# A change to a kernel

A Trainium2 kernel in raw Bass. Each change is traced through the code before it is run; then its result is given, and at the end why.

## The inputs

From the reference program:

~~~python
D_MODEL = 1024
BATCH = 1
SEQ = 512
DEPTH = 2
D_MIX = 1024
DA_HEADS = 4
DA_HEAD_DIM = 64
DA_V_DIM = 2 * DA_HEAD_DIM
DA_QK = DA_HEADS * 2 * DA_HEAD_DIM
DA_WIDTH = DA_HEADS * DA_V_DIM
HG_HEADS = 4
HG_K_DIM = 128
HG_V_DIM = 128
HG_K = HG_HEADS * HG_K_DIM
HG_WIDTH = HG_HEADS * HG_V_DIM
IN_SIZES = (DA_QK, DA_QK, DA_WIDTH, HG_K, HG_K, HG_K, HG_WIDTH, HG_WIDTH)
D_IN = DA_QK * 2 + DA_WIDTH + HG_K * 3 + HG_WIDTH * 2
D_FF = 2816
CONV_WIDTH = 3
ROPE_THETA = 10000.0
Q_BLOCK = 128
CHUNK = 64
EPS = 1e-6
EXP_CLAMP = 30.0
kernel_name = "hybrid_diffattn_hgrn2_convglu_encoder"
_drawn_inputs = setup_inputs
def setup_inputs(seed: int = 0) -> dict:
    key = jax.random.key(seed)
    ks = jax.random.split(key, 24)
    f32 = jnp.float32
    nrm = lambda k, shape, scale: jax.random.normal(k, shape, f32) * scale
    gain = lambda k, shape: 1.0 + 0.02 * jax.random.normal(k, shape, f32)
    x = jax.random.normal(ks[0], (BATCH, SEQ, D_MODEL), f32)
    offsets = jax.random.randint(ks[1], (BATCH, 1), 0, 1024, dtype=jnp.int32)
    positions = (jnp.arange(SEQ, dtype=jnp.int32)[None, :] + offsets).astype(jnp.int32)
    return {
        "x": x,
        "positions": positions,
        "mix_norm_g": gain(ks[2], (DEPTH, D_MODEL)),
        "w_in": nrm(ks[3], (DEPTH, D_MODEL, D_IN), D_MODEL ** -0.5),
        "q_norm_g": gain(ks[4], (DEPTH, DA_HEAD_DIM)),
        "k_norm_g": gain(ks[5], (DEPTH, DA_HEAD_DIM)),
        "lam_q1": nrm(ks[6], (DEPTH, DA_HEAD_DIM), 0.1),
        "lam_k1": nrm(ks[7], (DEPTH, DA_HEAD_DIM), 0.1),
        "lam_q2": nrm(ks[8], (DEPTH, DA_HEAD_DIM), 0.1),
        "lam_k2": nrm(ks[9], (DEPTH, DA_HEAD_DIM), 0.1),
        "diff_out_g": gain(ks[10], (DEPTH, DA_V_DIM)),
        "hg_lb_logits": nrm(ks[11], (DEPTH, 2, HG_K), 0.5),
        "hg_out_g": gain(ks[12], (DEPTH, HG_V_DIM)),
        "w_out": nrm(ks[13], (DEPTH, D_MIX, D_MODEL), D_MIX ** -0.5),
        "ffn_norm_g": gain(ks[14], (DEPTH, D_MODEL)),
        "w_up": nrm(ks[15], (DEPTH, D_MODEL, 2 * D_FF), D_MODEL ** -0.5),
        "conv_w": nrm(ks[16], (DEPTH, CONV_WIDTH, 2 * D_FF), CONV_WIDTH ** -0.5),
        "conv_b": nrm(ks[17], (DEPTH, 2 * D_FF), 0.02),
        "w_down": nrm(ks[18], (DEPTH, D_FF, D_MODEL), D_FF ** -0.5),
    }
def setup_inputs(seed=0):
    import zlib
    import numpy as np
    out = dict(_drawn_inputs(seed))
    spreads = {}
    factors = {'q_norm_g': 4.876,
     'k_norm_g': 4.176,
     'lam_q2': 5.402,
     'diff_out_g': 3.582,
     'hg_out_g': 5.563,
     'ffn_norm_g': 2.987,
     'conv_b': 3.035}
    for name, (base, spread) in spreads.items():
        noise = np.random.default_rng([zlib.crc32(name.encode()), seed]).standard_normal(out[name].shape)
        drawn = base * np.exp(spread * noise) if base else spread * noise
        out[name] = __import__('jax').numpy.asarray(drawn.astype(out[name].dtype))
    for name, factor in factors.items():
        out[name] = (out[name] * factor).astype(out[name].dtype)
    return out
~~~

## The kernel

This version passes the check below. Parts that the changes do not touch are left out, as marked.

~~~python
from contextlib import ExitStack
import numpy as np
import concourse.bass as bass
from concourse import mybir
F32 = mybir.dt.float32
F32R = mybir.dt.float32r
I32 = mybir.dt.int32
U8 = mybir.dt.uint8
ALU = mybir.AluOpType
ACT = mybir.ActivationFunctionType
AX = mybir.AxisListType
P = 128
D = 1024
S = 512
DEPTH = 2
HEADS = 4
HD = 64
DFF = 2816
EPS = 1e-6
KT = D // P
TT = S // P
FT = DFF // P
UNIT = KT * P
N_IN, N_OUT, N_UP, N_DOWN = 32, 8, 2 * FT, FT
U_OUT = N_IN
U_UP = U_OUT + N_OUT
U_DOWN = U_UP + N_UP
UNITS = U_DOWN + N_DOWN
U_ZF, U_ZB, U_HQ, U_HI, U_DQ, U_DK, U_DV, U_HG = range(0, 32, 4)
LEVELS = 11
ITEMS = 2 * (LEVELS + 1)
STEPS = 16
HEAD_ORDER = [("hg", 0), ("hg", 1), ("da", 0), ("da", 1), ("hg", 2), ("hg", 3), ("da", 2), ("da", 3)]
AHEAD = 8
# ... lines 35 to 58 left out
ORDER = schedule()
C_IDENT = 0
C_MEAN_D = C_IDENT + P
C_MEAN_H = C_MEAN_D + P
C_ROT = C_MEAN_H + P
C_FREQ = C_ROT + P
C_LAM = C_FREQ + 1
C_OML = C_LAM + DEPTH
C_EPS = C_OML + DEPTH
C_LN8 = C_EPS + 1
NC = C_LN8 + 1
R_MIXG, R_FFNG, R_QG, R_KG, R_DAG, R_HGG = 0, 8, 16, 17, 18, 19
R_LAM = 20
R_CONV = 24
NR = R_CONV + 8 * (FT + 2)
class Chain:
    def __init__(self, eng, sem, base=0):
        self.eng, self.sem, self.base, self.n = eng, sem, base, 0
    def __call__(self, ins):
        ins.then_inc(self.sem, 1)
        self.n += 1
        self.eng.wait_ge(self.sem, self.base + self.n)
def build(nc, xT, wts, cst, msk, par, lbl, pos, outT):
    ctx = ExitStack()
    mix = ExitStack()
    ffn = ExitStack()
    def sb(name, shape, dt=F32, scope=ctx):
        return scope.enter_context(nc.sbuf_tensor(name, shape, dt))
    def sem(name):
        s = ctx.enter_context(nc.semaphore(name))
        layer_sems.append(s)
        return s
    layer_sems = []
    with ctx:
        x = sb("x", [P, KT, S])
        hH = sb("hH", [P, KT, S], F32R)
        hL = sb("hL", [P, KT, S], F32R)
        raw = sb("raw", [P, 2, UNIT])
        wH = sb("wH", [P, 2, UNIT], F32R)
        wL = sb("wL", [P, 2, UNIT], F32R)
        C = sb("C", [P, NC])
        M = sb("M", [P, 7 * P], U8)
        R = sb("R", [P, NR])
        rms = sb("rms", [P, S])
        sq = sb("sq", [P, 2, S])
# ... lines 104 to 113 left out
        bank = [ctx.enter_context(nc.psum_tensor(f"bank{i}", [P, S], F32)) for i in range(8)]
        KK = sb("KK", [P, 2, HEADS * S], F32, mix)
        QQ = sb("QQ", [P, 2, HEADS * S], F32, mix)
        T = sb("T", [P, 2, HEADS * S], F32, mix)
        A = sb("A", [P, 2, TT, S], F32, mix)
        HI = sb("HI", [P, TT, S], F32, mix)
        V = sb("V", [P, TT, S], F32, mix)
        QK = sb("QK", [P, 8, S], F32, mix)
        E = sb("E", [P, 2, S], F32, mix)
# ... lines 123 to 125 left out
        W = sb("W", [P, S], F32, mix)
# ... lines 127 to 141 left out
        par_in = sem("par_in")
        pos_in = sem("pos_in")
        raw_in = [sem("raw_in0"), sem("raw_in1")]
        w_high = sem("w_high")
        w_split = sem("w_split")
        w_used = sem("w_used")
# ... lines 148 to 151 left out
        x_upd = sem("x_upd")
        sq_ready = sem("sq_ready")
        sq_used = sem("sq_used")
        rms_ln = sem("rms_ln")
        rms_ready = sem("rms_ready")
        hH_ready = sem("hH_ready")
        hL_ready = sem("hL_ready")
# ... lines 159 to 205 left out
        wd_done = sem("wd_done")
        dve_own = sem("dve_own")
        dve_ffn = sem("dve_ffn")
        pre_in = ctx.enter_context(nc.semaphore("pre_in"))
        pre_dve = ctx.enter_context(nc.semaphore("pre_dve"))
        pre_act = ctx.enter_context(nc.semaphore("pre_act"))
        x_in = [ctx.enter_context(nc.semaphore(f"x_in{k}")) for k in range(KT)]
        out_done = ctx.enter_context(nc.semaphore("out_done"))
        def cst_at(c, n=P):
            return C[:, c:c + n]
        def blocks(v, h):
            return v.rearrange("p (n two h) -> p n two h", two=2, h=h)
        def head(t, plane, hd, i=0, n=TT):
            return t[:, plane, hd * S + i * P:hd * S + (i + n) * P]
        def diag(r):
            return bass.AP(tensor=A[:].tensor, offset=r * TT * S, ap=[[2 * TT * S, P], [S + P, TT], [1, P]])
        def gs(hd):
            return T[:, hd // 2, (hd % 2) * 2 * S + S:(hd % 2) * 2 * S + 2 * S]
        def totals(pair, h):
            if h == 1:
                return T[:, :, pair * 2 * S:(pair + 1) * 2 * S]
            if h == 2:
                return wT[:].rearrange("p a k q -> p a (k q)")
            at = pair * 2 * S + S - 4 * S // h
            return T[:, :, at:at + 2 * S // h]
        def token_head(u):
            if U_HI < u <= U_DQ:
                return u - 1 - U_HI
            if U_DV < u <= U_HG:
                return u - 1 - U_DV + 4
            return None
        def score_bank(a, c):
            return bank[(2 if a > AHEAD and a % 2 else 4) + c]
        def scores_after(n):
            return [a for a in ((n + 1,) if n < AHEAD else (n + 1, n + 2) if n == AHEAD else (n + 2,)) if a < STEPS]
        def crossing(t, hd, i, h, left, n=1):
            side = HEADS * S * (1 if left == 0 else -1)
            return bass.AP(tensor=t[:].tensor, offset=left * HEADS * S + hd * S + i * P,
                           ap=[[2 * HEADS * S, P], [2 * h, n * P // (2 * h)], [side + h, 2], [1, h]])
        def out_head(p):
            kind, hd = HEAD_ORDER[p]
            return head(QQ, 0, hd) if kind == "hg" else QK[:, hd, :]
        lraw, le, lp = sm[:, 0:2, :], sm[:, 2:4, :], sm[:, 4:6, :]
        lmax, lsum = sm[:, 6, :], sm[:, 7, :]
        msk32 = KK[:, 0, 0:7 * P].bitcast(I32)
        with nc.Block() as block:
            @block.sync
            def _(sp_):
                for k in range(KT):
                    sp_.dma_start(x[:, k, :], xT[:, k, :]).then_inc(x_in[k], 16)
                sp_.dma_start(msk32, msk).then_inc(pre_in, 16)
                sp_.wait_ge(pre_in, 48)
            @block.vector
            def _(dve):
                ch = Chain(dve, pre_dve)
                dve.wait_ge(pre_in, 48)
                ch(dve.tensor_copy(lmax, lraw[:, 0, :]))
                for l in range(1, DEPTH):
                    ch(dve.tensor_tensor(lmax, lmax, lraw[:, l, :], ALU.max))
                for l in range(DEPTH):
                    ch(dve.tensor_tensor(le[:, l, :], lraw[:, l, :], lmax, ALU.subtract))
                dve.wait_ge(pre_act, 1)
                ch(dve.tensor_copy(lsum, le[:, 0, :]))
                for l in range(1, DEPTH):
                    ch(dve.tensor_tensor(lsum, lsum, le[:, l, :], ALU.add))
                ch(dve.reciprocal(lsum, lsum))
                for l in range(DEPTH):
                    ch(dve.tensor_tensor(lp[:, l, :], le[:, l, :], lsum, ALU.mult))
                ch(dve.tensor_copy(lmax, lp[:, 0, :]))
                for l in range(DEPTH):
                    if l:
                        ch(dve.tensor_tensor(lmax, lmax, lp[:, l, :], ALU.add))
                    ch(dve.tensor_tensor(lball[:, l, :], lmax, lp[:, 0, :], ALU.subtract))
                    ch(dve.tensor_scalar(lball[:, l, :], lball[:, l, :], 0.0, 1.0 - 1e-4, ALU.max, ALU.min))
                ch(dve.tensor_copy(M[:], msk32))
            @block.scalar
            def _(act):
                act.dma_start(lraw, lbl).then_inc(pre_in, 16)
                act.dma_start(C[:], cst).then_inc(pre_in, 16)
                act.wait_ge(pre_dve, 2 * DEPTH)
                act.activation(le, le, ACT.Exp).then_inc(pre_act, 1)
        with nc.Fori(0, DEPTH) as layer:
            with nc.Block() as block:
                @block.sync
                def _(sp_):
                    sp_.dma_start(R[:], par[bass.ds(layer, 1)].rearrange("a p n -> (a p) n")).then_inc(par_in, 16)
                    def load(s, row):
                        sp_.dma_start(raw[:, s, :], wts[bass.ds(row, 1)].rearrange("a p n -> (a p) n"))\
                           .then_inc(raw_in[s], 16)
                    for s in range(2):
                        load(s, layer * UNITS + s)
                    sp_.dma_start(posi, pos).then_inc(pos_in, 16)
                    with sp_.Fori(1, UNITS // 2) as j:
                        for s in range(2):
                            row = layer * UNITS + j * 2 + s
                            sp_.wait_ge(w_split, j * 2 + s - 1)
                            load(s, row)
                @block.gpsimd
                def _(pool):
                    def split(u, s):
                        pool.wait_ge(w_high, u + 1)
                        pool.tensor_tensor(wL[:, s, :], raw[:, s, :], wH[:, s, :].bitcast(F32), ALU.subtract)\
                            .then_inc(w_split, 1)
                    def split_now(u):
                        if u < UNITS:
                            split(u, u % 2)
                    def grow(pair, lv):
                        h = 2 ** (lv - 1)
                        tot = totals(pair, h)
                        pool.wait_ge(lv_mm, 22 * pair + 2 * lv + 2)
                        pool.wait_ge(hg_q, 10 * pair + lv + 1)
                        if pair + lv > 1:
                            pool.wait_ge(hg_k, 8 * pair + lv - 1)
                        if lv == 2:
                            pool.wait_ge(tot_ready, 7 * pair + 1)
                        if 1 < h < 128:
                            for d in range(2):
                                w = tot[:, d, :].rearrange("p (n two) -> p n two", two=2)
                                nxt = pool.tensor_tensor(totals(pair, 2 * h)[:, d, :], w[:, :, 0], w[:, :, 1], ALU.mult)
                            nxt.then_inc(tot_ready, 1)
                        n = S // h
                        for half in range(2):
                            v = blocks(KK[:, half, pair * 2 * S:(pair + 1) * 2 * S], h)[:, :, half, :]
                            w = tot[:, half, :].rearrange("p (n two o) -> p n two o", two=2, o=1)[:, :, 1 - half, :]
                            last = pool.tensor_tensor(v, v, w.to_broadcast([P, n, h]), ALU.mult)
                        last.then_inc(hg_k, 1)
                    def square(p):
                        kind, hd = HEAD_ORDER[p]
                        pool.wait_ge(*((oh_ready, hd + 1) if kind == "hg" else (od_ready, hd + 1)))
                        if p >= 2:
                            pool.wait_ge(o_sum, p - 1)
                        pool.tensor_tensor(sq[:, p % 2, :], out_head(p), out_head(p), ALU.mult).then_inc(o_sq, 1)
                    def post(p):
                        t = tmp[:, p % 2, :]
                        pool.wait_ge(y_ready, p + 1)
                        pool.tensor_scalar(hH[:, p, :], t, 1.0, 1.0, ALU.mult, ALU.mult).then_inc(yH_ready, 1)
                        pool.wait_ge(yH_ready, p + 1)
                        pool.tensor_tensor(hL[:, p, :], t, hH[:, p, :].bitcast(F32), ALU.subtract).then_inc(yL_ready, 1)
                    for kind, n in ORDER:
                        if kind == "unit":
                            if n == 0:
                                split_now(0)
                                split_now(1)
                            split_now(n + 2)
                        elif kind == "item":
                            pair, lv = divmod(n, LEVELS + 1)
                            if 1 <= lv <= 8:
                                grow(pair, lv)
                            if n == ITEMS - 1:
                                square(0)
                                square(1)
                        elif kind == "post":
                            post(n)
                            if n + 2 < 8:
                                square(n + 2)
                    with pool.Fori(N_IN // 2 + 1, UNITS // 2) as j:
                        for s in range(2):
                            split(j * 2 + s, s)
                @block.tensor
                def _(pe):
                    def triple(out, s, a, rhs_h, rhs_l, first, last):
                        pe.matmul(out, wH[:, s, a:a + P], rhs_h, start=first, stop=False)
                        pe.matmul(out, wL[:, s, a:a + P], rhs_h, start=False, stop=False)
                        return pe.matmul(out, wH[:, s, a:a + P], rhs_l, start=False, stop=last)
                    def column(u, out, norm=None):
                        pe.wait_ge(w_split, u + 1)
                        for k in range(KT):
                            if norm is not None:
                                if norm and k == 0:
                                    pe.wait_ge(x_upd, 3)
                                pe.wait_ge(sq_ready, 8 * norm + k + 1)
                                pe.matmul(bank[2][:], cst_at(C_MEAN_D), sq[:, k % 2, :], start=k == 0,
                                          stop=k == KT - 1).then_inc(sq_used, 1)
                                pe.wait_ge(hL_ready, 8 * norm + k + 1)
                            m = triple(out, u % 2, k * P, hH[:, k, :], hL[:, k, :], k == 0, k == KT - 1)
                        m.then_inc(w_used, 1)
                    def unit(u):
                        if u >= 2:
                            pe.wait_ge(unit_ev, u - 1)
                        column(u, bank[u % 2][:], 0 if u == 0 else None)
                        if U_DQ < u <= U_DV:
                            aux(u - 1 - U_DQ)
                        if token_head(u) is not None:
                            to_tokens(token_head(u))
                    def aux(n):
                        pe.wait_ge(qk_sq, n + 1)
                        if n:
                            pe.wait_ge(qk_ln, n)
                            pe.wait_ge(rope_cr, n)
                        else:
                            pe.wait_ge(set_up, 2)
                            pe.wait_ge(tok_ev, 4)
                        pe.matmul(bank[6][:], cst_at(C_MEAN_H), sq[:, n % 2, :], start=True, stop=True)
                        pe.matmul(bank[7][:], rotg[:, n // 4, :], QK[:, n, :], start=True, stop=True).then_inc(qk_aux, 1)
# ... lines 400 to 473 left out
                    def turn(a):
                        if a == 0:
                            pe.wait_ge(tok_ev, 7)
                        else:
                            pe.wait_ge(wT_ready, a)
                        pe.wait_ge(w_ready, a + 1)
                        for k in range(TT):
                            m = pe.transpose(bank[6][:, k * P:k * P + P], W[:, k * P:k * P + P], cst_at(C_IDENT))
                        m.then_inc(tr_mm, 1)
# ... lines 483 to 493 left out
                    def post(p):
                        pe.wait_ge(o_sq, p + 1)
                        if p:
                            pe.wait_ge(o_ln, p)
                        else:
                            pe.wait_ge(unit_ev, N_IN)
                        pe.matmul(bank[1][:], cst_at(C_MEAN_D), sq[:, p % 2, :], start=True, stop=True).then_inc(o_sum, 1)
# ... lines 501 to 540 left out
                    def pair(i, q, first):
                        for c in range(2):
                            b = bank[2 * q + c]
                            if first:
                                if q == 0 and c == 1:
                                    pe.wait_ge(x_upd, 2)
                                if q == 1:
                                    pe.wait_ge(x_upd, 8)
                                    pe.wait_ge(rms_ln, 2)
                                column(U_UP + 2 * q + c, b[:], 1 if q == 0 and c == 0 else None)
                                continue
                            pe.wait_ge(w_split, i * 4 + (U_UP + 2 * q + c + 1))
                            pe.wait_ge(up_ev, i * 4 + (2 * (q - 2) + c + 1))
                            for k in range(KT):
                                m = triple(b[:], c, k * P, hH[:, k, :], hL[:, k, :], k == 0, k == KT - 1)
                            m.then_inc(w_used, 1)
# ... lines 557 to 561 left out
                    def down(k, s, gh, gl, first, last):
                        pe.wait_ge(w_split, k + (U_DOWN + 1))
                        pe.wait_ge(gL_ready, k + 1)
                        for n in range(KT):
                            m_ = n if last else (n + 4) % KT
                            if first and m_ == 0:
                                pe.wait_ge(up_ev, 2 * FT)
                            m = triple(bank[m_][:], s, m_ * P, gh, gl, first, last)
                            if last and m_ < KT - 1:
                                m.then_inc(wd_done, 1)
                        m.then_inc(w_used, 1)
                    for k in range(2):
                        down(k, k, gH[:, k * S:(k + 1) * S], gL[:, k * S:(k + 1) * S], k == 0, False)
# ... lines 575 to 581 left out
                def _(act):
                    eps = cst_at(C_EPS, 1)
                    def high(u, s, turn, first=False, looped=False):
                        act.wait_ge(raw_in[s], turn)
                        if not first:
                            act.wait_ge(w_used, u - 1)
                        if looped:
                            act.sem_inc(gate_w, 1)
                        act.activation(wH[:, s, :], raw[:, s, :], ACT.Copy).then_inc(w_high, 1)
                    def high_now(u):
                        high(u, u % 2, 16 * (u // 2 + 1), u < 2)
                    def prepare(n, col):
                        for k in range(KT):
                            if n:
                                act.wait_ge(x_upd, k + 1)
                                if k == KT - 1:
                                    act.wait_ge(w_used, U_UP)
                            else:
                                act.wait_ge(x_in[k], 16)
                                if k == 0:
                                    act.wait_ge(par_in, 16)
                            act.activation(hH[:, k, :], x[:, k, :], ACT.Identity,
                                           scale=R[:, col + k:col + k + 1]).then_inc(hH_ready, 1)
                            if k >= 2:
                                act.wait_ge(sq_used, 8 * n + k - 1)
                            act.activation(sq[:, k % 2, :], x[:, k, :], ACT.Square).then_inc(sq_ready, 1)
                            if n == 0 and k in (0, 4):
                                high_now(k // 4)
                            if n == 1 and k == 4:
                                high_now(U_UP + 1)
                        act.wait_ge(sq_used, 8 * n + 8)
                        act.activation(rms[:], bank[2][:], ACT.Ln, bias=eps).then_inc(rms_ln, 1)
                        act.wait_ge(rms_ln, n + 1)
                        act.activation(rms[:], rms[:], ACT.Exp, scale=-0.5).then_inc(rms_ready, 1)
                    def logs():
                        nc.scalar.preload_act_table_set("natural_log_exp_and_others")
                    logs()
                    prepare(0, R_MIXG)
                    act.wait_ge(lam_sum, 1)
                    act.activation(lamc[:, 2:4], bank[3][:, 0:2], ACT.Exp, scale=0.5 * D).then_inc(lam_exp, 1)
                    def rope_stats(n):
                        act.wait_ge(qk_aux, n + 1)
                        if n >= 2:
                            act.wait_ge(rope_done, n - 1)
                        r = rstd[:, n % 2, :]
                        act.activation(r, bank[6][:], ACT.Ln, bias=eps).then_inc(qk_ln, 1)
                        act.wait_ge(qk_ln, n + 1)
                        act.activation(r, r, ACT.Exp, scale=-0.5,
                                       bias=cst_at(C_LN8, 1) if n < 4 else 0.0).then_inc(qk_rstd, 1)
                    def tokens(n):
                        act.wait_ge(tok_tr, n + 1)
                        dst = HI if n < 4 else V
                        act.activation(dst[:, :, (n % 4) * P:(n % 4 + 1) * P],
                                       bank[6 + n % 2][:].rearrange("p (i c) -> p i c", i=TT), ACT.Copy)\
                            .then_inc(tok_ev, 1)
                    def unit(u):
# ... lines 638 to 642 left out
                        if u < U_HQ:
# ... lines 644 to 646 left out
                            act.activation(sp[:, u % 2, :], ev[:, u % 2, :], ACT.Sigmoid)
                            act.activation(sn[:, u % 2, :], ev[:, u % 2, :], ACT.Sigmoid, scale=-1.0).then_inc(z_sig, 1)
                        elif u == U_HI + 1:
                            act.wait_ge(angles, 1)
# ... lines 651 to 698 left out
                    def back(a):
                        act.wait_ge(tr_mm, a + 1)
                        if a == 0:
                            act.wait_ge(hg_q, 10 + 4)
                            act.wait_ge(hg_k, 8 + 2)
                            act.wait_ge(tot_ready, 7 + 2)
                        if a >= 2:
                            act.wait_ge(pv_mm, a - 1)
                        act.activation(wT[:, a % 2, :, :], bank[6][:].rearrange("p (k q) -> p k q", k=TT), ACT.Copy)\
                            .then_inc(wT_ready, 1)
                    def exponentials(a):
                        act.wait_ge(neg_max, a + 1)
                        if a == 0:
                            act.wait_ge(rope_cr, 8)
                        else:
                            act.wait_ge(w_ready, a)
                        for c in range(2):
                            e = act.activation(E[:, c, :], score_bank(a, c)[:], ACT.Exp,
                                               bias=sm[:, a, c:c + 1], accum_out=sm[:, a, 2 + c:3 + c])
                        e.then_inc(exps, 1)
                    def head_out(hd):
                        act.wait_ge(pv_mm, 4 * hd + 4)
                        act.activation(QK[:, hd, :], bank[7][:], ACT.Copy).then_inc(od_ready, 1)
                    def post(p):
                        act.wait_ge(o_sum, p + 1)
                        if p >= 2:
                            act.wait_ge(y_ready, p - 1)
                        r = rstd[:, p % 2, :]
                        act.activation(r, bank[1][:], ACT.Ln, bias=eps, scale=float(D // P)).then_inc(o_ln, 1)
                        act.wait_ge(o_ln, p + 1)
                        act.activation(r, r, ACT.Exp, scale=-0.5).then_inc(o_rstd, 1)
                    for kind, n in ORDER:
                        if kind == "unit":
# ... lines 732 to 748 left out
                            post(n)
                    for u in range(U_OUT, U_UP - 1):
                        high_now(u + 2)
                    prepare(1, R_FFNG)
                    def pair(i, q, first):
                        for c, dst in enumerate((ua, uv)):
                            u = U_UP + 2 * q + c + 2
                            if first:
                                high_now(u)
                            else:
                                high(i * 4 + u, c, i * 32 + 16 * (u // 2 + 1), looped=True)
                            if not first:
                                act.wait_ge(g_ready, i * 2 + (q - 1))
                            act.wait_ge(up_ev, i * 4 + (2 * q + c + 1))
                            act.activation(dst[:, q, :], uu[:, q, c, :], ACT.Identity, bias=cw[:, q, 4 * c + 3:4 * c + 4],
                                           scale=cw[:, q, 4 * c + 1:4 * c + 2]).then_inc(conv_init, 1)
                        act.wait_ge(conv_done, i * 4 + (2 * q + 1))
                        act.activation(ua[:, q, :], ua[:, q, :], ACT.Silu).then_inc(silu_done, 1)
                        act.wait_ge(g_ready, i * 2 + (q + 1))
                        act.sem_inc(gate_a, 1)
                        cols = gH[:, q * S:q * S + S] if first else gH[:, bass.ds(i * (2 * S) + q * S, S)]
                        act.activation(cols, gt[:, q, :], ACT.Copy).then_inc(gH_ready, 1)
                    for q in range(2):
                        pair(0, q, True)
# ... lines 773 to 775 left out
                    with act.Fori(U_DOWN // 2 + 1, UNITS // 2) as j:
                        for s in range(2):
                            high(j * 2 + s, s, j * 16 + 16, looped=True)
                @block.vector
                def _(dve):
                    ch = Chain(dve, dve_own)
                    def low(n, k, col):
                        dve.wait_ge(hH_ready, 8 * n + k + 1)
                        dve.scalar_tensor_tensor(hL[:, k, :], x[:, k, :], R[:, col + k:col + k + 1],
                                                 hH[:, k, :].bitcast(F32), ALU.mult, ALU.subtract).then_inc(hL_ready, 1)
                    dve.wait_ge(par_in, 16)
                    lv4 = R[:, R_LAM:R_LAM + 4].rearrange("p (a b) -> p a b", b=2)
                    dve.tensor_tensor(lamc[:, 0:2], lv4[:, :, 0], lv4[:, :, 1], ALU.mult).then_inc(set_up, 1)
                    for k in range(KT):
                        low(0, k, R_MIXG)
                    ch(dve.tensor_copy(lb[:], lball[:].rearrange("p l c -> p (l c)")[:, bass.ds(layer * 8, 8)]))
                    ch(dve.tensor_scalar(omlb[:], lb[:], -1.0, 1.0, ALU.mult, ALU.add))
                    ch(dve.tensor_copy(lamc[:, 4:5], C[:, bass.ds(layer + C_LAM, 1)]))
# ... lines 794 to 798 left out
                    def rotary(part):
                        TWO_PI = 2 * np.pi
# ... lines 801 to 803 left out
                        BIG = float(1.5 * 2 ** 23)
                        PI = float(np.nextafter(np.float32(np.pi), np.float32(0)))
# ... lines 806 to 860 left out
                    def forget(n):
# ... lines 862 to 869 left out
                        ch(dve.tensor_scalar(f, f, 1.0, None, ALU.min))
                        dve.tensor_scalar(head(KK, d, hd), s_n, omlb[:, n:n + 1], None, ALU.mult).then_inc(z_done, 1)
                    def prep(pair):
                        cols = slice(pair * 2 * S, (pair + 1) * 2 * S)
                        if pair:
                            dve.wait_ge(lv_mm, 2 * 7 + 2)
                        dve.wait_ge(z_done, 8)
                        ch(dve.tensor_tensor(kx[:].rearrange("p a t -> p (a t)"), KK[:, 0, cols], KK[:, 1, cols], ALU.add))
                        dve.wait_ge(unit_ev, U_HQ + 2 * pair + 2)
                        dve.tensor_tensor(QQ[:, 0, cols], QQ[:, 1, cols], T[:, 1, cols], ALU.mult).then_inc(hg_q, 1)
                    def item(n):
# ... lines 881 to 883 left out
                            dve.wait_ge(hg_q, 10 * pair + 1)
                            dve.wait_ge(lv_mm, 22 * pair + 2)
                            dve.tensor_tensor(QQ[:, 1, cols], QQ[:, 1, cols], T[:, 0, cols], ALU.mult).then_inc(hg_q, 1)
                        if 1 <= lv <= 7:
                            m = M[:, (lv - 1) * P:lv * P].rearrange("p (o t) -> p o t", o=1).to_broadcast([P, TT, P])
                            for r in range(2):
                                dve.wait_ge(lv_mm, 22 * pair + 2 * lv + r + 1)
# ... lines 891 to 914 left out
                    def row_max(a):
                        dve.wait_ge(sc_mm, a + 1)
                        for c in range(2):
                            m = dve.tensor_reduce(sm[:, a, c:c + 1], score_bank(a, c)[:], axis=AX.X, op=ALU.max, negate=True)
                        m.then_inc(neg_max, 1)
                    def combine(a):
                        dve.wait_ge(exps, a + 1)
                        ch(dve.reciprocal(sm[:, a, 4:6], sm[:, a, 2:4]))
                        ch(dve.tensor_tensor(sm[:, a, 6:7], sm[:, a, 5:6], lamc[:, 7:8], ALU.mult))
                        ch(dve.tensor_scalar(E[:, 0, :], E[:, 0, :], sm[:, a, 4:5], None, ALU.mult))
                        if a:
                            dve.wait_ge(tr_mm, a)
                        dve.scalar_tensor_tensor(W[:], E[:, 1, :], sm[:, a, 6:7], E[:, 0, :], ALU.mult, ALU.add)\
                           .then_inc(w_ready, 1)
                    def post(p):
                        kind, hd = HEAD_ORDER[p]
                        dve.wait_ge(o_rstd, p + 1)
                        if p >= 2:
                            dve.wait_ge(yL_ready, p - 1)
                        t = tmp[:, p % 2, :]
                        if kind == "hg":
                            ch(dve.scalar_tensor_tensor(t, out_head(p), R[:, R_HGG:R_HGG + 1], rstd[:, p % 2, :],
                                                        ALU.mult, ALU.mult))
                            dve.wait_ge(gs_done, hd + 1)
                            dve.tensor_tensor(t, t, gs(hd), ALU.mult).then_inc(y_ready, 1)
                        else:
                            dve.scalar_tensor_tensor(t, out_head(p), dag[:, 0:1], rstd[:, p % 2, :],
                                                     ALU.mult, ALU.mult).then_inc(y_ready, 1)
# ... lines 943 to 967 left out
                    for m_ in range(KT):
                        if m_ < KT - 1:
                            dve.wait_ge(wo_done, m_ + 1)
                        else:
                            dve.wait_ge(w_used, U_UP)
                        dve.tensor_tensor(x[:, m_, :], x[:, m_, :], bank[m_][:], ALU.add).then_inc(x_upd, 1)
                        if m_ >= 1:
                            low(1, m_ - 1, R_FFNG)
                    low(1, KT - 1, R_FFNG)
                    for q in range(2):
                        ch(dve.tensor_copy(cw[:, q, :], R[:, R_CONV + 8 * q:R_CONV + 8 * q + 8]))
                    dve.wait_ge(rms_ready, 2)
                    def pair(i, q, first, own):
                        for c in range(2):
                            dve.wait_ge(w_used, i * 4 + (U_UP + 2 * q + c + 1))
                            dve.tensor_tensor(uu[:, q, c, :], bank[2 * q + c][:], rms[:], ALU.mult).then_inc(up_ev, 1)
                        for c, dst in enumerate((ua, uv)):
                            w = lambda n: cw[:, q, 4 * c + n:4 * c + n + 1]
                            dve.wait_ge(conv_init, i * 4 + (2 * q + c + 1))
                            own(dve.scalar_tensor_tensor(dst[:, q, 1:S], uu[:, q, c, 0:S - 1], w(0), dst[:, q, 1:S],
                                                         ALU.mult, ALU.add))
                            dve.scalar_tensor_tensor(dst[:, q, 0:S - 1], uu[:, q, c, 1:S], w(2), dst[:, q, 0:S - 1],
                                                     ALU.mult, ALU.add).then_inc(conv_done, 1)
                        dve.wait_ge(silu_done, i * 2 + (q + 1))
                        dve.wait_ge(conv_done, i * 4 + (2 * q + 2))
                        dve.tensor_tensor(gt[:, q, :], ua[:, q, :], uv[:, q, :], ALU.mult).then_inc(g_ready, 1)
                        dve.wait_ge(gH_ready, i * 2 + (q + 1))
                        at = slice(q * S, q * S + S) if first else bass.ds(i * (2 * S) + q * S, S)
                        dve.tensor_tensor(gL[:, at], gt[:, q, :], gH[:, at].bitcast(F32), ALU.subtract)\
                           .then_inc(gL_ready, 1)
                        dve.wait_ge(gL_ready, i * 2 + (q + 1))
                        at = R_CONV + 8 * (q + 2)
                        nxt = R[:, at:at + 8] if first else R[:, bass.ds(i * 16 + at, 8)]
                        own(dve.tensor_copy(cw[:, q, :], nxt))
# ... lines 1002 to 1009 left out
                    for m_ in range(KT):
                        if m_ < KT - 1:
                            dve.wait_ge(wd_done, m_ + 1)
                        else:
                            dve.wait_ge(w_used, UNITS)
                        dve.tensor_tensor(x[:, m_, :], x[:, m_, :], bank[m_][:], ALU.add).then_inc(x_upd, 1)
            with nc.Block() as block:
                @block.sync
                def _(sp_):
                    for s in layer_sems:
                        sp_.sem_clear(s)
        with nc.Block() as block:
            @block.sync
            def _(sp_):
                sp_.dma_start(outT, x[:]).then_inc(out_done, 16)
                sp_.wait_ge(out_done, 16)
def constants():
    c = np.zeros((P, NC), np.float32)
# ... lines 1028 to 1046 left out
def masks():
    i = np.arange(P)
    return np.concatenate([((i[:, None] // h) ^ 1) == i[None, :] // h for h in 2 ** np.arange(7)], axis=1)\
        .astype(np.int32)
def columns(w):
    d, r, n = w.shape
    return w.reshape(d, KT, P, n // P, P).transpose(0, 3, 2, 1, 4).reshape(d, n // P, P, KT * P)
def kernel(**inputs):
# ... lines 1055 to 1061 left out
    w_down = g["w_down"].reshape(DEPTH, FT, P, UNIT)
    wts = np.concatenate([columns(part[n]) for n in (4, 5, 3, 6, 0, 1, 2, 7)] + [w_out, w_up, w_down],
                         axis=1).reshape(DEPTH * UNITS, P, UNIT)
    par = np.zeros((DEPTH, P, NR), np.float32)
    par[:, :, R_MIXG:R_MIXG + 8] = g["mix_norm_g"].reshape(DEPTH, KT, P).transpose(0, 2, 1)
    par[:, :, R_FFNG:R_FFNG + 8] = g["ffn_norm_g"].reshape(DEPTH, KT, P).transpose(0, 2, 1)
    for col, name in ((R_QG, "q_norm_g"), (R_KG, "k_norm_g"), (R_LAM, "lam_q1"), (R_LAM + 1, "lam_k1"),
                      (R_LAM + 2, "lam_q2"), (R_LAM + 3, "lam_k2")):
        par[:, :, col] = np.concatenate([g[name], g[name]], axis=1)
    par[:, :, R_DAG] = g["diff_out_g"]
    par[:, :, R_HGG] = g["hg_out_g"]
    conv = np.concatenate([g["conv_w"], g["conv_b"][:, None]], axis=1)
    conv = conv.reshape(DEPTH, 4, 2, FT, P).transpose(0, 4, 3, 2, 1)
    par[:, :, R_CONV:R_CONV + 8 * FT] = conv.reshape(DEPTH, P, 8 * FT)
    lbl = np.ascontiguousarray(g["hg_lb_logits"].reshape(DEPTH, 8, P).transpose(2, 0, 1))
    pos = np.ascontiguousarray(np.broadcast_to(g["positions"].reshape(1, S), (P, S)))
    xT = np.ascontiguousarray(g["x"].reshape(S, KT, P).transpose(2, 1, 0))
    arrays = {"xT": xT, "wts": wts, "cst": constants(), "msk": masks(), "par": par, "lbl": lbl, "pos": pos}
    nc = bacc.Bacc("TRN2", target_bir_lowering=False, num_devices=1)
    aps = {k: nc.dram_tensor(k, a.shape, mybir.dt.from_np(a.dtype), kind="ExternalInput").ap() for k, a in arrays.items()}
    out = nc.dram_tensor("outT", (P, KT, S), F32, kind="ExternalOutput").ap()
# ... lines 1083 to 1087 left out
~~~

## The check

Each version is built for the chip and then run in the instruction-level simulator with its race detector on. The run must end, and the outputs must be finite and agree with the reference within bounds. A version can fail by a data race, a semaphore race, a deadlock, NaN or inf, wrong values, a read of memory that it has not written, or a refusal by the build. The simulator fills memory that was never written with NaN and refuses most reads of bytes that still belong to an earlier tile.

## Change 1, to the kernel above

~~~diff
--- before.py
+++ after.py
@@ -207,6 +207,7 @@
         dve_own = sem("dve_own")
         dve_ffn = sem("dve_ffn")
         pre_in = ctx.enter_context(nc.semaphore("pre_in"))
+        masks_in = ctx.enter_context(nc.semaphore("masks_in"))
         pre_dve = ctx.enter_context(nc.semaphore("pre_dve"))
         pre_act = ctx.enter_context(nc.semaphore("pre_act"))
         x_in = [ctx.enter_context(nc.semaphore(f"x_in{k}")) for k in range(KT)]
@@ -245,20 +246,32 @@
         def out_head(p):
             kind, hd = HEAD_ORDER[p]
             return head(QQ, 0, hd) if kind == "hg" else QK[:, hd, :]
+        def next_high(act, k, n):
+            act.activation(hH[:, k, :], x[:, k, :], ACT.Identity, scale=R[:, R_MIXG + k:R_MIXG + k + 1])\
+               .then_inc(hH_ready, 1)
+        def low(dve, k, n, col):
+            dve.wait_ge(hH_ready, 8 * n + k + 1)
+            dve.scalar_tensor_tensor(hL[:, k, :], x[:, k, :], R[:, col + k:col + k + 1], hH[:, k, :].bitcast(F32),
+                                     ALU.mult, ALU.subtract).then_inc(hL_ready, 1)
+        def load_params(sp_, row):
+            sp_.dma_start(R[:], par[row].rearrange("a p n -> (a p) n")).then_inc(par_in, 16)
         lraw, le, lp = sm[:, 0:2, :], sm[:, 2:4, :], sm[:, 4:6, :]
         lmax, lsum = sm[:, 6, :], sm[:, 7, :]
-        msk32 = KK[:, 0, 0:7 * P].bitcast(I32)
         with nc.Block() as block:
             @block.sync
             def _(sp_):
+                load_params(sp_, slice(0, 1))
                 for k in range(KT):
                     sp_.dma_start(x[:, k, :], xT[:, k, :]).then_inc(x_in[k], 16)
-                sp_.dma_start(msk32, msk).then_inc(pre_in, 16)
-                sp_.wait_ge(pre_in, 48)
+                sp_.wait_ge(pre_in, 32)
+            @block.gpsimd
+            def _(pool):
+                pool.wait_ge(w_high, 1)
+                pool.tensor_tensor(wL[:, 0, :], raw[:, 0, :], wH[:, 0, :].bitcast(F32), ALU.subtract).then_inc(w_split, 1)
             @block.vector
             def _(dve):
                 ch = Chain(dve, pre_dve)
-                dve.wait_ge(pre_in, 48)
+                dve.wait_ge(pre_in, 16)
                 ch(dve.tensor_copy(lmax, lraw[:, 0, :]))
                 for l in range(1, DEPTH):
                     ch(dve.tensor_tensor(lmax, lmax, lraw[:, l, :], ALU.max))
@@ -277,29 +290,41 @@
                         ch(dve.tensor_tensor(lmax, lmax, lp[:, l, :], ALU.add))
                     ch(dve.tensor_tensor(lball[:, l, :], lmax, lp[:, 0, :], ALU.subtract))
                     ch(dve.tensor_scalar(lball[:, l, :], lball[:, l, :], 0.0, 1.0 - 1e-4, ALU.max, ALU.min))
-                ch(dve.tensor_copy(M[:], msk32))
+                for k in range(KT):
+                    low(dve, k, 0, R_MIXG)
             @block.scalar
             def _(act):
                 act.dma_start(lraw, lbl).then_inc(pre_in, 16)
+                for s in range(2):
+                    act.dma_start(raw[:, s, :], wts[s]).then_inc(raw_in[s], 16)
                 act.dma_start(C[:], cst).then_inc(pre_in, 16)
+                act.dma_start(M[:].bitcast(I32), msk).then_inc(masks_in, 16)
                 act.wait_ge(pre_dve, 2 * DEPTH)
                 act.activation(le, le, ACT.Exp).then_inc(pre_act, 1)
+                act.wait_ge(raw_in[0], 16)
+                act.activation(wH[:, 0, :], raw[:, 0, :], ACT.Copy).then_inc(w_high, 1)
+                act.wait_ge(par_in, 16)
+                for k in range(KT):
+                    act.wait_ge(x_in[k], 16)
+                    next_high(act, k, 0)
         with nc.Fori(0, DEPTH) as layer:
             with nc.Block() as block:
                 @block.sync
                 def _(sp_):
-                    sp_.dma_start(R[:], par[bass.ds(layer, 1)].rearrange("a p n -> (a p) n")).then_inc(par_in, 16)
                     def load(s, row):
                         sp_.dma_start(raw[:, s, :], wts[bass.ds(row, 1)].rearrange("a p n -> (a p) n"))\
                            .then_inc(raw_in[s], 16)
-                    for s in range(2):
-                        load(s, layer * UNITS + s)
                     sp_.dma_start(posi, pos).then_inc(pos_in, 16)
-                    with sp_.Fori(1, UNITS // 2) as j:
+                    with sp_.Fori(1, UNITS // 2 + 1) as j:
                         for s in range(2):
                             row = layer * UNITS + j * 2 + s
                             sp_.wait_ge(w_split, j * 2 + s - 1)
                             load(s, row)
+                    sp_.wait_ge(dve_ffn, 3 * FT)
+                    load_params(sp_, bass.ds(layer + 1, 1))
+                    for s in range(2):
+                        sp_.wait_ge(raw_in[s], 16 * (UNITS // 2 + 1))
+                    sp_.wait_ge(par_in, 32)
                 @block.gpsimd
                 def _(pool):
                     def split(u, s):
@@ -344,7 +369,6 @@
                     for kind, n in ORDER:
                         if kind == "unit":
                             if n == 0:
-                                split_now(0)
                                 split_now(1)
                             split_now(n + 2)
                         elif kind == "item":
@@ -361,6 +385,7 @@
                     with pool.Fori(N_IN // 2 + 1, UNITS // 2) as j:
                         for s in range(2):
                             split(j * 2 + s, s)
+                    split(UNITS, 0)
                 @block.tensor
                 def _(pe):
                     def triple(out, s, a, rhs_h, rhs_l, first, last):
@@ -590,25 +615,11 @@
                         act.activation(wH[:, s, :], raw[:, s, :], ACT.Copy).then_inc(w_high, 1)
                     def high_now(u):
                         high(u, u % 2, 16 * (u // 2 + 1), u < 2)
-                    def prepare(n, col):
-                        for k in range(KT):
-                            if n:
-                                act.wait_ge(x_upd, k + 1)
-                                if k == KT - 1:
-                                    act.wait_ge(w_used, U_UP)
-                            else:
-                                act.wait_ge(x_in[k], 16)
-                                if k == 0:
-                                    act.wait_ge(par_in, 16)
-                            act.activation(hH[:, k, :], x[:, k, :], ACT.Identity,
-                                           scale=R[:, col + k:col + k + 1]).then_inc(hH_ready, 1)
-                            if k >= 2:
-                                act.wait_ge(sq_used, 8 * n + k - 1)
-                            act.activation(sq[:, k % 2, :], x[:, k, :], ACT.Square).then_inc(sq_ready, 1)
-                            if n == 0 and k in (0, 4):
-                                high_now(k // 4)
-                            if n == 1 and k == 4:
-                                high_now(U_UP + 1)
+                    def square(n, k):
+                        if k >= 2:
+                            act.wait_ge(sq_used, 8 * n + k - 1)
+                        act.activation(sq[:, k % 2, :], x[:, k, :], ACT.Square).then_inc(sq_ready, 1)
+                    def root(n):
                         act.wait_ge(sq_used, 8 * n + 8)
                         act.activation(rms[:], bank[2][:], ACT.Ln, bias=eps).then_inc(rms_ln, 1)
                         act.wait_ge(rms_ln, n + 1)
@@ -616,7 +627,11 @@
                     def logs():
                         nc.scalar.preload_act_table_set("natural_log_exp_and_others")
                     logs()
-                    prepare(0, R_MIXG)
+                    for k in range(KT):
+                        square(0, k)
+                        if k == 1:
+                            high_now(1)
+                    root(0)
                     act.wait_ge(lam_sum, 1)
                     act.activation(lamc[:, 2:4], bank[3][:, 0:2], ACT.Exp, scale=0.5 * D).then_inc(lam_exp, 1)
                     def rope_stats(n):
@@ -749,7 +764,16 @@
                             post(n)
                     for u in range(U_OUT, U_UP - 1):
                         high_now(u + 2)
-                    prepare(1, R_FFNG)
+                    for k in range(KT):
+                        act.wait_ge(x_upd, k + 1)
+                        if k == KT - 1:
+                            act.wait_ge(w_used, U_UP)
+                        act.activation(hH[:, k, :], x[:, k, :], ACT.Identity,
+                                       scale=R[:, R_FFNG + k:R_FFNG + k + 1]).then_inc(hH_ready, 1)
+                        square(1, k)
+                        if k == 4:
+                            high_now(U_UP + 1)
+                    root(1)
                     def pair(i, q, first):
                         for c, dst in enumerate((ua, uv)):
                             u = U_UP + 2 * q + c + 2
@@ -776,18 +800,16 @@
                     with act.Fori(U_DOWN // 2 + 1, UNITS // 2) as j:
                         for s in range(2):
                             high(j * 2 + s, s, j * 16 + 16, looped=True)
+                    high_now(UNITS)
+                    act.wait_ge(par_in, 32)
+                    for k in range(KT):
+                        act.wait_ge(x_upd, KT + k + 1)
+                        next_high(act, k, 2)
                 @block.vector
                 def _(dve):
                     ch = Chain(dve, dve_own)
-                    def low(n, k, col):
-                        dve.wait_ge(hH_ready, 8 * n + k + 1)
-                        dve.scalar_tensor_tensor(hL[:, k, :], x[:, k, :], R[:, col + k:col + k + 1],
-                                                 hH[:, k, :].bitcast(F32), ALU.mult, ALU.subtract).then_inc(hL_ready, 1)
-                    dve.wait_ge(par_in, 16)
                     lv4 = R[:, R_LAM:R_LAM + 4].rearrange("p (a b) -> p a b", b=2)
                     dve.tensor_tensor(lamc[:, 0:2], lv4[:, :, 0], lv4[:, :, 1], ALU.mult).then_inc(set_up, 1)
-                    for k in range(KT):
-                        low(0, k, R_MIXG)
                     ch(dve.tensor_copy(lb[:], lball[:].rearrange("p l c -> p (l c)")[:, bass.ds(layer * 8, 8)]))
                     ch(dve.tensor_scalar(omlb[:], lb[:], -1.0, 1.0, ALU.mult, ALU.add))
                     ch(dve.tensor_copy(lamc[:, 4:5], C[:, bass.ds(layer + C_LAM, 1)]))
@@ -884,6 +906,8 @@
                             dve.wait_ge(hg_q, 10 * pair + 1)
                             dve.wait_ge(lv_mm, 22 * pair + 2)
                             dve.tensor_tensor(QQ[:, 1, cols], QQ[:, 1, cols], T[:, 0, cols], ALU.mult).then_inc(hg_q, 1)
+                        if n == 1:
+                            dve.wait_ge(masks_in, 16)
                         if 1 <= lv <= 7:
                             m = M[:, (lv - 1) * P:lv * P].rearrange("p (o t) -> p o t", o=1).to_broadcast([P, TT, P])
                             for r in range(2):
@@ -972,8 +996,8 @@
                             dve.wait_ge(w_used, U_UP)
                         dve.tensor_tensor(x[:, m_, :], x[:, m_, :], bank[m_][:], ALU.add).then_inc(x_upd, 1)
                         if m_ >= 1:
-                            low(1, m_ - 1, R_FFNG)
-                    low(1, KT - 1, R_FFNG)
+                            low(dve, m_ - 1, 1, R_FFNG)
+                    low(dve, KT - 1, 1, R_FFNG)
                     for q in range(2):
                         ch(dve.tensor_copy(cw[:, q, :], R[:, R_CONV + 8 * q:R_CONV + 8 * q + 8]))
                     dve.wait_ge(rms_ready, 2)
@@ -1013,11 +1037,17 @@
                         else:
                             dve.wait_ge(w_used, UNITS)
                         dve.tensor_tensor(x[:, m_, :], x[:, m_, :], bank[m_][:], ALU.add).then_inc(x_upd, 1)
+                        if m_ >= 1:
+                            low(dve, m_ - 1, 2, R_MIXG)
+                    low(dve, KT - 1, 2, R_MIXG)
             with nc.Block() as block:
                 @block.sync
                 def _(sp_):
                     for s in layer_sems:
                         sp_.sem_clear(s)
+                    for s, n in ((par_in, 16), (raw_in[0], 16), (raw_in[1], 16), (w_high, 1), (w_split, 1),
+                                 (hH_ready, KT), (hL_ready, KT)):
+                        sp_.sem_inc(s, n)
         with nc.Block() as block:
             @block.sync
             def _(sp_):
@@ -1047,7 +1077,7 @@
 def masks():
     i = np.arange(P)
     return np.concatenate([((i[:, None] // h) ^ 1) == i[None, :] // h for h in 2 ** np.arange(7)], axis=1)\
-        .astype(np.int32)
+        .astype(np.uint8).view(np.int32)
 def columns(w):
     d, r, n = w.shape
     return w.reshape(d, KT, P, n // P, P).transpose(0, 3, 2, 1, 4).reshape(d, n // P, P, KT * P)
@@ -1062,17 +1092,18 @@
     w_down = g["w_down"].reshape(DEPTH, FT, P, UNIT)
     wts = np.concatenate([columns(part[n]) for n in (4, 5, 3, 6, 0, 1, 2, 7)] + [w_out, w_up, w_down],
                          axis=1).reshape(DEPTH * UNITS, P, UNIT)
-    par = np.zeros((DEPTH, P, NR), np.float32)
-    par[:, :, R_MIXG:R_MIXG + 8] = g["mix_norm_g"].reshape(DEPTH, KT, P).transpose(0, 2, 1)
-    par[:, :, R_FFNG:R_FFNG + 8] = g["ffn_norm_g"].reshape(DEPTH, KT, P).transpose(0, 2, 1)
+    wts = np.concatenate([wts, np.zeros((2, P, UNIT), np.float32)])
+    par = np.zeros((DEPTH + 1, P, NR), np.float32)
+    par[:DEPTH, :, R_MIXG:R_MIXG + 8] = g["mix_norm_g"].reshape(DEPTH, KT, P).transpose(0, 2, 1)
+    par[:DEPTH, :, R_FFNG:R_FFNG + 8] = g["ffn_norm_g"].reshape(DEPTH, KT, P).transpose(0, 2, 1)
     for col, name in ((R_QG, "q_norm_g"), (R_KG, "k_norm_g"), (R_LAM, "lam_q1"), (R_LAM + 1, "lam_k1"),
                       (R_LAM + 2, "lam_q2"), (R_LAM + 3, "lam_k2")):
-        par[:, :, col] = np.concatenate([g[name], g[name]], axis=1)
-    par[:, :, R_DAG] = g["diff_out_g"]
-    par[:, :, R_HGG] = g["hg_out_g"]
+        par[:DEPTH, :, col] = np.concatenate([g[name], g[name]], axis=1)
+    par[:DEPTH, :, R_DAG] = g["diff_out_g"]
+    par[:DEPTH, :, R_HGG] = g["hg_out_g"]
     conv = np.concatenate([g["conv_w"], g["conv_b"][:, None]], axis=1)
     conv = conv.reshape(DEPTH, 4, 2, FT, P).transpose(0, 4, 3, 2, 1)
-    par[:, :, R_CONV:R_CONV + 8 * FT] = conv.reshape(DEPTH, P, 8 * FT)
+    par[:DEPTH, :, R_CONV:R_CONV + 8 * FT] = conv.reshape(DEPTH, P, 8 * FT)
     lbl = np.ascontiguousarray(g["hg_lb_logits"].reshape(DEPTH, 8, P).transpose(2, 0, 1))
     pos = np.ascontiguousarray(np.broadcast_to(g["positions"].reshape(1, S), (P, S)))
     xT = np.ascontiguousarray(g["x"].reshape(S, KT, P).transpose(2, 1, 0))
~~~

### Trace

1. The diff, hunk by hunk.
- New semaphore `masks_in`, outside `layer_sems`.
- New helpers `next_high`, `low` and `load_params`; `msk32` goes.
- First block, sync: R row 0 and `x` are loaded, then `wait_ge(pre_in, 32)`. Pool splits unit 0. The vector wait becomes `pre_in` 16, and `low` for layer 0 is added.
- First block, scalar: DMAs of `lraw`, `raw[0]`, `raw[1]`, C and M on its queue, then the `wH[0]` and `hH` writes.
- Layer sync: the load loop runs one trip more, then R is reloaded behind `dve_ffn`.
- Layer pool: `split_now(0)` goes, `split(UNITS, 0)` is added.
- Layer scalar: `prepare` becomes `square` and `root`; the tail adds `high_now(UNITS)` and `next_high` with n = 2.
- Layer vector: the `par_in` wait and first `low` go; a `masks_in` wait and a tail `low` with n = 2 are added.
- Clear block: `sem_inc` presets after the clears.
- Host: masks packed as bytes, two zero weight units, one extra par row.

2. Unit counts. UNITS = 32 + 8 + 44 + 22 = 106. The load loop is `Fori(1, UNITS // 2 + 1)`, so j = 1..53. At j = 1, rows 2 and 3 wait for `w_split` 1 and 2. At j = 26, rows 52 and 53 wait for 51 and 52. At j = 53, rows 106 and 107 wait for 105 and 106, which are the splits of units 104 and 105. In layer 1 the last rows are 212 and 213; `wts` now has 214 units, so both are in bounds.

3. Does `raw_in` reach its new values? Each slot starts a layer at 16 and gains 53 × 16 = 848, giving 864. `high_now(106)` waits for 16·(53+1) = 864, and sync waits for 16·54 = 864. Each load follows the split of the unit before it in that slot, and that split follows the earlier load's full count, so two loads never share a `raw_in` in flight.

4. `w_high` and `w_split`. Unit 0 leaves both at 1. Inside the layer `high_now(1)` and `split_now(1)` give 2; ORDER's units reach split 33; the pool loop covers j = 17..52, units 34 to 105. `split(106, 0)` waits for `w_high` 107. `high_now(106)` waits for `w_used` 105, so PE has finished unit 104, the last user of `wH[0]` and `wL[0]`. The split waits behind that write, which covers `wL[0]` too.

5. Can the tail deadlock? Scalar needs load 106 (split 104), then `w_used` 105, then `par_in` 32, then `x_upd` 9 to 16. PE's last unit, 105, needs `w_split` 106 and nothing from the tail. Vector's `low(m_-1, n=2)` needs `hH_ready` 16 + m_, which scalar gives after `x_upd` 8 + m_, already incremented. No cycle appears. Sync's `dve_ffn` ≥ 3·FT = 66 would match three `own` calls per f-tile over 22 tiles if all tiles use the `dve_ffn` chain. Which chain the first two tiles use is in a left-out part, so that count is not settled.

6. Is R overwritten under a reader? The last vector read of R in the FFN is the `cw` copy, the third `own` of each pair, which the 66 is meant to cover. Scalar's R_FFNG reads come before the `hH` values that the up matmuls consume. The tail's R reads follow scalar's `par_in` 32, and vector's follow `hH_ready`. Layer 1 loads par row 2, which exists.

7. `hH` and `hL` rewritten at the tail. `x_upd` 9 needs `wd_done`, which comes from a down matmul, and the Trainium skill says matmuls complete in program order. The up matmuls that read `hH` and `hL` are therefore over.

8. Presets. After the clears, sync adds 16 to `par_in` and both `raw_in`, 1 to `w_high` and `w_split`, 8 to `hH_ready` and `hL_ready`. These equal the values the first block leaves: one R load, one load per slot, one copy, one split, eight each. They sit behind the block boundary that already separates the clears from the layer's waits.

9. Masks. M is 7·128 = 896 bytes per partition, or 224 int32; the host array of 896 uint8 viewed as int32 has 224 columns. The first reader is item 1, after `dve.wait_ge(masks_in, 16)`. `masks_in` has a single increment and is never cleared, so it serves both layers.

10. First block, `pre_in`. Who increments it? `act.dma_start(lraw, lbl).then_inc(pre_in, 16)` and `act.dma_start(C[:], cst).then_inc(pre_in, 16)`, with two `raw` loads between them and no wait anywhere. The total is 32, so sync's wait for 32 means both landed. The vector wait is now `dve.wait_ge(pre_in, 16)`, meant to mean that `lraw` has landed.

11. Does 16 mean that? Being first on the scalar queue would help only if completion were in issue order. The Trainium skill's DMA page says completion is not FIFO per issuing engine, that each participating SDMA engine posts its own +1, and that two DMAs in flight on one semaphore let an early engine of the later one fill the count for the earlier. Here any mixture of `lraw` and C increments can make 16: with 8 from each, `lmax` is copied from partly unwritten `lraw`. The old wait for 48 took all three increments and was free of this. Nothing else orders the vector's first read: `pre_act` comes later and follows from the vector itself.

12. Remaining places in the first block. `x_in[k]` is one semaphore per tile, and scalar waits on each. `par_in` has one load there. Scalar's Exp waits for `pre_dve` 4, and the chain's fourth increment is the second subtract: 1 + 1 + 2. Vector's `low` reads R and `x` behind `hH_ready`, which scalar increments after its `par_in` and `x_in` waits. The `raw[1]` load is awaited in the layer by `high_now(1)`.

13. Weighing. The counts, presets and tail agree on the printed lines, apart from the unseen `dve_ffn` chain. The certain fault by structure is the wait for 16 on `pre_in` with two unordered DMAs incrementing it: different increments can meet it, and it stands at the start of the program, whatever timing one run shows. The read of unwritten `lraw` would be its consequence and ranks below. The forecast is a semaphore race on `pre_in`.

Verdict before the run: it fails with a semaphore race (chance of passing: 14 in 100).

### Result

The version failed with a semaphore race.

~~~text
SemaphoreRace: DVE (I-69) waits for semaphore $168 pre_in >= 16, which can be met by Activation (I-118) (incremented it to 16) and also by Activation (I-121) (incremented it to 32): on hardware the wait may pass after either.
~~~

## Trying a fix

Steps 10 and 11 found it: I-69 is vector's `dve.wait_ge(pre_in, 16)`; Activation's I-118 and I-121 are the `lraw` and C DMAs. The repair gives C its own semaphore, awaited by sync, so vector still starts on `lraw` alone, as the change intended.

~~~diff
--- before.py
+++ after.py
@@ -209,4 +209,5 @@
         pre_in = ctx.enter_context(nc.semaphore("pre_in"))
         masks_in = ctx.enter_context(nc.semaphore("masks_in"))
+        cst_in = ctx.enter_context(nc.semaphore("cst_in"))
         pre_dve = ctx.enter_context(nc.semaphore("pre_dve"))
         pre_act = ctx.enter_context(nc.semaphore("pre_act"))
@@ -264,5 +265,5 @@
                 for k in range(KT):
                     sp_.dma_start(x[:, k, :], xT[:, k, :]).then_inc(x_in[k], 16)
-                sp_.wait_ge(pre_in, 32)
+                sp_.wait_ge(cst_in, 16)
             @block.gpsimd
             def _(pool):
@@ -298,5 +299,5 @@
                 for s in range(2):
                     act.dma_start(raw[:, s, :], wts[s]).then_inc(raw_in[s], 16)
-                act.dma_start(C[:], cst).then_inc(pre_in, 16)
+                act.dma_start(C[:], cst).then_inc(cst_in, 16)
                 act.dma_start(M[:].bitcast(I32), msk).then_inc(masks_in, 16)
                 act.wait_ge(pre_dve, 2 * DEPTH)
~~~

`pre_in` now has one increment of 16, from `lraw`, and vector waits for exactly that. Sync holds the first block's end until C has landed, so every layer read of C follows it. The new semaphore is used once and stays outside `layer_sems`, so no clear touches it. The remaining risk is a fault hidden until now, chiefly the `dve_ffn` count of 66, which rests on a left-out chain. It weighs little against a pass. Chance of passing: 85 in 100.

The patched version passed the check.

The run confirms that with C on `cst_in` the race on `pre_in` is gone and that nothing hidden behind it shows in the simulator; the patched version was not run on a chip. The patch cures the fault and gives up nothing: vector still waits for `lraw` alone. The `dve_ffn` count of 66, a left-out matter in the forecast, held in the run. No other printed place needs mending.

## Why change 1 failed

A wait for a partial count says which transfer landed only if no other transfer in flight can add to that count. The rule comes from the message and from the Trainium skill's DMA page. Before the change, vector's wait for 48 took the increments of all three loads, so no subset could meet it. A chip could let the vector engine copy `lraw` before it has fully landed and compute wrong bounds (not run).

The trace in hindsight. The forecast before the change's run was right. Step 11 decided it, after step 10 counted the increments of `pre_in` as 2 × 16 = 32 against a wait for 16. Steps 2, 3, 9 and 12 hold on recount: 32 + 8 + 44 + 22 = 106 units; 16 + 53 × 16 = 864 for `raw_in`; 896 mask bytes are 224 int32; 1 + 1 + 2 = 4 for `pre_dve`. Step 5 rested on left-out lines for `dve_ffn` reaching 66, and step 6 leaned on it. The patched version passed the check and leaves the `dve_ffn` wait, the presets and the tail untouched, so in the simulator those doubts close. The unwritten `lraw` read that step 13 ranked second comes from the same shared count, which the patched version no longer has.

To carry over. When a wait on a semaphore shared by several DMAs in flight asks for less than their total, whether the wait was lowered or a DMA was added, check which transfers' increments can make up that count; queue order does not pick the first.
